# A change to a kernel

A Trainium2 kernel in Tile for eight cores. Each change is traced through the code before it is run; then its result is given, and at the end why.

## The inputs

From the reference program:

~~~python
D_MODEL = 2048
BATCH = 1
SEQ = 256
DEPTH = 2
PLE_DIM = 256
MIX_WIDTH = D_MODEL
DN_WIDTH = MIX_WIDTH // 2
HG_WIDTH = MIX_WIDTH - DN_WIDTH
DN_HEAD_DIM = 128
DN_HEADS = DN_WIDTH // DN_HEAD_DIM
HG_HEAD_DIM = 128
HG_HEADS = HG_WIDTH // HG_HEAD_DIM
CONV_WIDTH = 4
DN_CHUNK = 64
HG_CHUNK = 64
NORM_EPS = 1e-6
L2_EPS = 1e-6
SPLITS = (3 * DN_WIDTH, DN_WIDTH, DN_HEADS, DN_HEADS, HG_WIDTH, HG_WIDTH, HG_WIDTH, HG_WIDTH)
IN_WIDTH = sum(SPLITS)
kernel_name = "hybrid_gdn_hgrn2_parallel_heads"
_drawn_inputs = setup_float32
def setup_float32(seed: int = 0) -> dict:
    key = jax.random.key(0)
    ks = jax.random.split(key, 16)
    f32 = jnp.float32
    x = jax.random.normal(ks[0], (BATCH, SEQ, D_MODEL), f32)
    p = jax.random.normal(ks[1], (DEPTH, BATCH, SEQ, PLE_DIM), f32)
    norm_w = 1.0 + 0.02 * jax.random.normal(ks[2], (DEPTH, D_MODEL), f32)
    w_in = jax.random.normal(ks[3], (DEPTH, D_MODEL, IN_WIDTH), f32) * D_MODEL ** -0.5
    dn_conv_w = jax.random.normal(ks[4], (DEPTH, CONV_WIDTH, 3 * DN_WIDTH), f32) * CONV_WIDTH ** -0.5
    dn_A_log = jnp.log(jax.random.uniform(ks[5], (DEPTH, DN_HEADS), f32, 1.0, 16.0))
    dt = jnp.exp(jax.random.uniform(ks[6], (DEPTH, DN_HEADS), f32, np.log(1e-3), np.log(1e-1)))
    dn_dt_bias = dt + jnp.log(-jnp.expm1(-dt))
    dn_norm_w = 1.0 + 0.02 * jax.random.normal(ks[7], (DEPTH, DN_HEAD_DIM), f32)
    hg_lb_logits = 0.5 * jax.random.normal(ks[8], (DEPTH, HG_WIDTH), f32)
    hg_norm_w = 1.0 + 0.02 * jax.random.normal(ks[9], (DEPTH, HG_HEAD_DIM), f32)
    w_out = jax.random.normal(ks[10], (DEPTH, MIX_WIDTH, D_MODEL), f32) * MIX_WIDTH ** -0.5
    w_ple_up = jax.random.normal(ks[11], (DEPTH, PLE_DIM, D_MODEL), f32) * PLE_DIM ** -0.5
    w_ple_gate = jax.random.normal(ks[12], (DEPTH, D_MODEL, D_MODEL), f32) * D_MODEL ** -0.5
    final_norm_w = 1.0 + 0.02 * jax.random.normal(ks[13], (D_MODEL,), f32)
    return {"x": x, "p": p, "norm_w": norm_w, "w_in": w_in, "dn_conv_w": dn_conv_w,
            "dn_A_log": dn_A_log, "dn_dt_bias": dn_dt_bias, "dn_norm_w": dn_norm_w,
            "hg_lb_logits": hg_lb_logits, "hg_norm_w": hg_norm_w, "w_out": w_out,
            "w_ple_up": w_ple_up, "w_ple_gate": w_ple_gate, "final_norm_w": final_norm_w}
def setup_float32(seed=0):
    import zlib
    import numpy as np
    out = dict(_drawn_inputs(seed))
    spreads = {}
    factors = {'norm_w': 2.826,
     'dn_norm_w': 6.296,
     'hg_lb_logits': 3.452,
     'hg_norm_w': 6.043,
     'final_norm_w': 2.774}
    for name, (base, spread) in spreads.items():
        noise = np.random.default_rng([zlib.crc32(name.encode()), seed]).standard_normal(out[name].shape)
        drawn = base * np.exp(spread * noise) if base else spread * noise
        out[name] = __import__('jax').numpy.asarray(drawn.astype(out[name].dtype))
    for name, factor in factors.items():
        out[name] = (out[name] * factor).astype(out[name].dtype)
    return out
def setup_inputs():
    return {k: jnp.asarray(v).astype(jnp.bfloat16) for k, v in setup_float32(0).items()}
~~~

## The kernel

This version passes the check below. Parts that the changes do not touch are left out, as marked.

~~~python
from concourse import mybir
import concourse.bass as bass
import contextlib
F32 = mybir.dt.float32
BF = mybir.dt.bfloat16
I32 = mybir.dt.int32
ALU = mybir.AluOpType
ACT = mybir.ActivationFunctionType
ALL = ("core_a", "core_b", "hbm")
GROUPS = [list(range(8))]
EPS = 1e-6
SYNC = mybir.DependencyInfo(mybir.DependencyClass.Sync, mybir.DependencyReason.DATA)
# ... lines 13 to 22 left out
OFF = {"q": 0, "k": 1024, "v": 2048, "z": 3072, "hq": 4112, "hf": 5136, "hi": 6160, "hz": 7184}
LAT = 0.19
ET = mybir.EngineType
class Ev:
    def __init__(self, t=None):
        self.t = t
# ... lines 29 to 31 left out
class Sched:
# ... lines 33 to 36 left out
    def add(self, gen, prio=5, t=0.0):
# ... lines 38 to 59 left out
    def run(self):
        while self.threads:
            moved = True
            while moved:
                moved = False
                for th in list(self.threads):
# ... lines 66 to 86 left out
                    elif r[0] == "go":
# ... lines 88 to 92 left out
            cand = []
            for th in self.threads:
                if th.req[0] in self.clk:
                    s = self.start(th)
                    if s is not None:
                        cand.append((s, th.prio, th))
            assert cand, "schedule is stuck " + str([(t_.gen.__name__, t_.gen.gi_frame.f_lineno, t_.t, t_.req if t_.req[0] != "w" else "w") for t_ in self.threads])
            s0, _, first = min(cand, key=lambda c: (c[0], c[1]))
            e0 = first.req[0]
            s, _, th = min((c for c in cand if c[2].req[0] == e0 and c[0] <= s0 + (0.2 if e0 == "P" else 0.2)), key=lambda c: (c[1], c[0]))
            tok = None
            if len(th.req) > 2 and th.req[2] is not None:
                tok = Ev()
                self.rings[th.req[2]][1].append(tok)
            self.clk[e0] = s + th.req[1]
            th.t = s + th.req[1] + (th.req[3] if len(th.req) > 3 else LAT)
            self.step(th, tok)
def kernel(tc, ins, outs):
    nc = tc.nc
    ins = {k_: v_[tuple(slice(None) for _ in v_.shape)] for k_, v_ in ins.items()}
    with contextlib.ExitStack() as es:
        es.enter_context(
            tc.manual_schedule(
                engines={ET.PE, ET.Activation, ET.DVE, ET.Pool}
            )
        )
        build(tc, nc, ins, outs[0], es)
def build(tc, nc, ins, out, es):
    V, S, G, T = nc.vector, nc.scalar, nc.gpsimd, nc.tensor
    cst = es.enter_context(tc.sbuf_pool(name="cst", bufs=1))
    wp = es.enter_context(tc.sbuf_pool(name="wp", bufs=1))
    sb = es.enter_context(tc.sbuf_pool(name="sb", bufs=1))
    wk = es.enter_context(tc.sbuf_pool(name="wk", bufs=1))
    w2 = es.enter_context(tc.sbuf_pool(name="w2", bufs=2))
    pm = es.enter_context(tc.psum_pool(name="pm", bufs=1))
    pc = es.enter_context(tc.psum_pool(name="pc", bufs=2))
    pi = es.enter_context(tc.psum_pool(name="pi", bufs=2))
    pg = es.enter_context(tc.psum_pool(name="pg", bufs=2))
    sch = Sched({"mm": 4, "c": 2, "i": 2, "g": 2})
    acc = [pm.tile([128, 2, 256], F32, name=f"acc{b}") for b in range(2)]
    n_acc = [0]
    def mm_slot():
        i = n_acc[0]
        n_acc[0] += 1
        return acc[i % 2][:, (i // 2) % 2, :]
    S.preload_act_table_set("natural_log_exp_and_others")
    vec = sb.tile([48, 128], BF, name="vec")
    nc.sync.dma_start(out=vec[0:16, :], in_=ins["norm_w"][0].rearrange("(k p) -> k p", p=128))
    xs = sb.tile([128, 2, 2048], BF, name="xs", tag="b8a")
    x_ap = ins["x"][0].rearrange("(t p) d -> p t d", p=128)
    for t in range(2):
        nc.scalar.dma_start(out=xs[:, t, :], in_=x_ap[:, t, :])
    nc.sync.dma_start(out=vec[42:44, :], in_=ins["dn_norm_w"])
    nc.sync.dma_start(out=vec[44:46, :], in_=ins["hg_norm_w"])
    nc.sync.dma_start(out=vec[46:48, :], in_=ins["hg_lb_logits"])
    pid = nc.sync.partition_id()
# ... lines 149 to 155 stand in the diff
            W[l][nm] = wp.tile([128, 16, 144 if nm == "hf" else 128], BF, name=f"w{nm}{l}", tag=f"w{nm}")
        dst = W[l][nm][:, ks, 0:128]
        return nc.sync.dma_start(out=dst, in_=win[l][:, ks, bass.ds(pid * 128 + OFF[nm], 128)])
    def load_ba(l):
        return nc.sync.dma_start(out=W[l]["hf"][:, :, 128:144], in_=win[l][:, :, 4096:4112])
    def load_wide(which, l):
        src = ins["w_out" if which == "wo" else "w_ple_gate"]
        t_ = wp.tile([128, 16, 256], BF, name=f"{which}{l}", tag=which)
        (wo if which == "wo" else wg)[l] = t_
        return nc.sync.dma_start(out=t_[:], in_=src[l].rearrange("(k p) n -> p k n", p=128))
    pin = sb.tile([128, 2, 2, 256], BF, name="pin")
    def load_p(l):
        a = nc.sync.dma_start(out=pin[:, l, :, :], in_=ins["p"][l, 0].rearrange("(t p) d -> p t d", p=128))
        wu[l] = wp.tile([128, 2, 256], BF, name=f"wu{l}")
        b = nc.sync.dma_start(out=wu[l][:], in_=ins["w_ple_up"][l].rearrange("(k p) n -> p k n", p=128))
        return [a, b]
    def after(dmas, what):
        for d in dmas:
            tc.add_manual_dep(d.ins, what.ins.name, SYNC, reason="bulk load behind exchange")
    load_block(0, "k")
    nc.sync.dma_start(
        out=vec[16:40, :].unsqueeze(1),
        in_=ins["dn_conv_w"].rearrange("l t (c h d) -> (l t c) h d", c=3, d=128)[:, bass.ds(pid, 1), :],
    )
    nc.sync.dma_start(
        out=vec[40:42, :],
        in_=ins["norm_w"][1].rearrange("(k p) -> k p", p=128)[bass.ds(pid * 2, 2), :],
    )
    sc_in = sb.tile([128, 2, 2], BF, name="sc_in")
    nc.sync.dma_start(out=sc_in[:, 0, :], in_=ins["dn_A_log"].rearrange("l h -> h l").to_broadcast([128, 2]))
    nc.sync.dma_start(out=sc_in[:, 1, :], in_=ins["dn_dt_bias"].rearrange("l h -> h l").to_broadcast([128, 2]))
    xo = sb.tile([128, 2, 256], BF, name="xo")
    for nm in ("hf", "hq", "v", "q", "hi", "hz", "z"):
        load_block(0, nm)
        if nm == "hf":
            load_ba(0)
        if nm == "hq":
            nc.sync.dma_start(out=xo[:], in_=x_ap[:, :, bass.ds(pid * 256, 256)])
            load_p(0)
    load_wide("wo", 0)
    load_wide("wg", 0)
    load_block(1, "k")
    load_block(1, "hf")
    load_ba(1)
    fnw = sb.tile([128, 256], BF, name="fnw")
    ARR0 = {"k": 8.6, "hf": 12.5, "hq": 15.4, "v": 19.5, "q": 22.4, "hi": 25.3, "hz": 28.2, "z": 31.2}
    cc_ = cst.tile([128, 4], F32, name="cc_")
    V.memset(cc_[:, 0:1], 1.0)
    V.memset(cc_[:, 1:2], EPS)
    V.memset(cc_[:, 2:3], 128.0 * EPS * EPS)
    one_c, eps_c, epsq_c = cc_[:, 0:1], cc_[:, 1:2], cc_[:, 2:3]
    ones_bf = cst.tile([128, 128], BF, name="ones_bf")
    V.memset(ones_bf[:], 1.0)
    ones_f = cst.tile([128, 128], F32, name="ones_f")
    V.memset(ones_f[:], 1.0)
    o16_b = cst.tile([128, 128], BF, name="o16_b")
# ... lines 212 to 233 left out
    for nm in ("k", "q", "v"):
# ... lines 235 to 237 left out
    ss0 = sb.tile([128, 2], F32, name="ss0")
    sqj = sb.tile([128, 2048], BF, name="sqj", tag="Am")
    hT0 = sb.tile([128, 16, 256], BF, name="hT0", tag="b8b")
    nw0 = cst.tile([128, 16], F32, name="nw0")
    rcol0 = sb.tile([128, 2], F32, name="rcol0")
    ssh = sb.tile([128, 2, 2], F32, name="ssh")
    dgr = sb.tile([128, 2, 128], BF, name="dgr")
    ev_xn = [Ev(), Ev()]
    ge = sb.tile([128, 8, 128], BF, name="ge", tag="Qx")
# ... lines 247 to 254 left out
    h_in = sb.tile([128, 2, 256], F32, name="h_0")
    pT = sb.tile([128, 2, 2, 256], BF, name="pT")
    vpid = nc.vector.partition_id()
    ev_diag, ev_lm, ev_cm, ev_sc, ev_h0 = [Ev(), Ev()], Ev(), Ev(), Ev(), Ev()
    ev_hT = [Ev() for _ in range(4)]
# ... lines 260 to 266 left out
        tok = yield ("P", cost, tag)
# ... lines 268 to 277 left out
        tok = yield ("P", 0.1, "i")
# ... lines 279 to 283 left out
    def t_sq(t):
# ... lines 285 to 288 left out
        yield ("go", t_sqv(t, t0), 0)
        yield ("at", t0)
        yield ("A", 1.05)
        S.activation(sqj[:, 0:1024], xs[:, t, 0:1024], ACT.Square, accum_out=ssh[:, t, 0:1])
# ... lines 293 to 296 left out
        S.activation(rcol0[:, t : t + 1], ss0[:, t : t + 1], ACT.Ln, scale=1.0 / 2048, bias=eps_c)
        yield ("A", 0.1)
        S.activation(rcol0[:, t : t + 1], rcol0[:, t : t + 1], ACT.Exp, scale=-0.5)
# ... lines 300 to 304 left out
    ev_ss = [Ev(), Ev()]
    ev_rs0 = Ev()
    def t_sqv(t, t0):
# ... lines 308 to 311 left out
        V.scalar_tensor_tensor(
            sqj[:, 1024:2048], xs[:, t, 1024:2048], 1.0, xs[:, t, 1024:2048], op0=ALU.mult, op1=ALU.mult,
            accum_out=ssh[:, t, 1:2],
        )
        yield ("f", ev_ss[t])
    def t_xpose(t, q):
        yield ("w", ev_xn[t])
        pool, tag = ((pi, "i"), (pg, "g"))[q % 2]
        tok = yield ("P", 0.43, tag)
# ... lines 321 to 325 left out
        if q == 1 or (q == 3 and t == 0):
            for j in range(4):
                yield ("A", 0.25, None, 0.0)
                S.activation(
                    hT0[:, 4 * q + j, t * 128 : (t + 1) * 128], tp[:, j, :], ACT.Copy, scale=nw0[:, 4 * q + j : 4 * q + j + 1]
# ... lines 331 to 341 left out
    def t_vc():
        yield ("at", 8.8)
        tok = yield ("P", 0.1, "c")
# ... lines 345 to 355 left out
        yield ("go", t_diag3(), 12)
        yield ("go", t_diag2(), 4)
        yield ("go", t_lb(), 9)
    def t_diag2():
        for i in (0, 3, 6, 9, 2, 5, 8, 11):
            yield ("A", 0.29, None, 0.0)
            S.activation(diag[:, i, :], idb, ACT.Copy, scale=vc[:, 16 + i : 17 + i])
# ... lines 363 to 368 left out
    def t_lm():
# ... lines 370 to 374 left out
        V.tensor_tensor(lm[:, 0:7, :], ge[:, 0:7, :], ge[:, 1:8, :], op=ALU.subtract)
# ... lines 376 to 405 left out
    def t_lb():
# ... lines 407 to 410 left out
        V.tensor_scalar(lbt[:, 1:3], vc[:, 46:48], lbt[:, 0:1], None, op0=ALU.subtract)
# ... lines 412 to 422 left out
        tok = yield ("P", 0.3, "c")
# ... lines 424 to 428 left out
    def t_res():
        yield ("at", 21.0)
        for c in range(2):
# ... lines 432 to 436 left out
            S.activation(h_in[:, c, :], tp[:], ACT.Copy)
# ... lines 438 to 440 left out
    def layer(l):
        w = W[l]
        E = {}
        def ev(n):
            return E.setdefault(n, Ev())
        if l == 0:
# ... lines 447 to 449 left out
            E["rbc"] = E["rcol"] = Ev(0.0)
            h = h_in
            kgroups = [(list(range(4 * q, 4 * q + 4)), ev_hT[q]) for q in range(4)]
        else:
            evx = X["evx"]
            hk = [evx[:, :, k // 2, (k % 2) * 128 : (k % 2) * 128 + 128] for k in range(16)]
            hkt = [[hk[k][:, t, :] for t in range(2)] for k in range(16)]
            rbc = sb.tile([128, 256], F32, name="rbc1")
            rcol = sb.tile([128, 2], F32, name="rcol1")
            h = X["hn"]
        korder = list(range(16))
        evyb = sb.tile([128, 8, 256], BF, name=f"evyb{l}", tag="evyb")
        evya = sb.tile([128, 2, 8, 128], BF, name=f"evya{l}", tag="evya")
        evh = [sb.tile([128, 8, 256], BF, name=f"evh{l}{c}", tag=f"evh{c}") for c in range(2)]
# ... lines 464 to 471 left out
        else:
            X["open_a"] = open_a
        trig = {}
        def send(cc, slot, dst, src, key, delay=2.9, repeat="R p f -> S p R f"):
            inc = cc.remote_dma_broadcast_einops(dst, src, remote_sem=cc.sems[slot], repeat=repeat)
            trig[key] = cc.last_trigger
# ... lines 478 to 480 left out
        def part(nm, ps, ks, begin, end, skip=1, tt=None):
            n = 2 if tt is None else 3
            for i, k in enumerate(ks):
                if i % n == 0 and (i or skip):
                    last = i + n >= len(ks) and end
                    yield ("P", 0.225 if nm == "hf" else 0.2, None, LAT if last else 0.0)
# ... lines 487 to 491 left out
        def t_proj():
            blocks = ["k", "hf", "hq", "v", "q", "hi", "hz", "z"]
            for nm in blocks:
                if l == 0:
                    yield ("at", ARR0[nm])
                else:
                    yield ("w", X["arr"][nm])
                if l == 1 and nm in ("k", "hf"):
                    if nm == "k":
                        yield ("go", t_first("k"), 4)
                    else:
                        yield ("go", t_first("hf"), 5)
                        yield ("w", ev("first"))
                    continue
                if nm in ("hf", "hi"):
                    tok = yield ("P", 0.26, "c" if nm == "hf" else "mm", 0.0)
                    ps = hf_tile() if nm == "hf" else mm_slot().rearrange("p (a b) -> p a b", a=2)
                    yield from part(nm, ps, korder, True, True, 0, 0)
                    yield from part(nm, ps, korder, True, True, 1, 1)
                    yield ("go", (t_f if nm == "hf" else t_i)(ps, tok), PR[nm])
# ... lines 512 to 523 left out
                yield ("go", consume(nm, ps, tok), PR[nm])
            yield ("f", ev("proj"))
        def t_first(nm):
            yield ("w", X["x0"])
            if nm == "hf":
# ... lines 529 to 534 left out
            yield ("w", X["x1"])
            yield from part(nm, ps, korder, True, True, 1, 1)
            if nm == "k":
                yield ("go", consume("k", ps, tok), PR["k"])
            else:
                yield ("f", ev("first"))
                yield ("go", t_f(ps, tok), PR["hf"])
        PR = {"k": 1, "ba": 1, "q": 3, "hf": 2, "hi": 3, "hq": 2, "v": 3, "hz": 4, "z": 4}
        def consume(nm, ps, tok):
            if nm in ("k", "q", "v"):
                return t_conv(nm, ps, tok)
            if nm == "hq":
                return t_hq(ps, tok)
            return t_z(nm, ps, tok)
        def sigm(src, nm, tok=None, out=None):
            e = wk.tile([128, 256], F32, name=f"e_{nm}")
            yield ("A", 0.3)
            S.activation(e[:], src, ACT.Exp, scale=-1.0)
# ... lines 553 to 559 left out
            S.activation(out, e[:], ACT.Exp, scale=-1.0)
# ... lines 561 to 568 left out
        def t_conv(nm, ps, tok):
            xpad = xpads[nm]
            yield ("w", ev("rbc"))
            if l == 0:
                yield ("A", 0.3)
                S.activation(xpad[:, 3:259], ps[:], ACT.Copy)
# ... lines 575 to 591 left out
            if nm == "v":
# ... lines 593 to 597 left out
                for t in range(2):
                    yield ("A", 0.18, None, 0.0 if t == 0 else LAT)
                    S.activation(vt[:, t, :], vtp[:, t, :], ACT.Copy, scale=bcol[:, t : t + 1])
# ... lines 601 to 603 left out
            if nm == "q":
# ... lines 605 to 615 left out
                S.activation(sq[:], x_[:], ACT.Square, scale=0.128)
# ... lines 617 to 620 left out
            S.activation(sq[:], x_[:], ACT.Square)
# ... lines 622 to 626 left out
            S.activation(e[:], ssp[:], ACT.Ln, scale=1.0, bias=eps_c)
# ... lines 628 to 630 left out
            S.activation(r_[:], e[:], ACT.Exp, scale=-0.5)
# ... lines 632 to 637 left out
        def t_ba(ps, tok):
# ... lines 639 to 650 left out
            yield ("go", t_beta(), 1)
            yield from t_decay()
        def t_rms():
            yield ("w", X["b"])
            tok = yield ("P", 0.25, "g")
            rps = pg.tile([128, 258], F32, name="rps", tag="g")
            for t in range(2):
                T.matmul(
                    rps[:, 256 + t : 257 + t], X["evb"][:, t * 128 : (t + 1) * 128], o16_b[:, 0:1],
                    start=True, stop=True,
                )
            T.matmul(rps[:, 0:256], o16_b[:], X["evb"][:], start=True, stop=True)
            yield ("A", 0.1)
            S.activation(rcol[:], rps[:, 256:258], ACT.Ln, scale=1.0 / 2048, bias=eps_c)
            yield ("A", 0.36)
            S.activation(rbc[:], rps[:, 0:256], ACT.Ln, scale=1.0 / 2048, bias=eps_c)
            yield ("f", tok)
            yield ("A", 0.31, None, 0.0)
            S.activation(rbc[:], rbc[:], ACT.Exp, scale=-0.5)
            yield ("A", 0.1)
            S.activation(rcol[:], rcol[:], ACT.Exp, scale=-0.5)
            yield ("f", ev("rbc"), ev("rcol"))
        def t_beta():
            be = wk.tile([128, 2], F32, name="be")
            yield ("A", 0.1)
            S.activation(be[:], bac[:, :, 0], ACT.Exp, scale=-1.0)
# ... lines 677 to 681 left out
            S.activation(bcol[:], be[:], ACT.Exp, scale=-1.0)
# ... lines 683 to 697 left out
        def t_decay():
# ... lines 699 to 708 left out
            S.activation(ab[:], ab[:], ACT.Exp, scale=-1.0)
# ... lines 710 to 717 left out
            V.tensor_tensor(gh[:, 1, :], ab[:], gh[:, 0, :], op=ALU.subtract)
# ... lines 719 to 739 left out
            V.tensor_scalar(De[:, 0:256], sp[:, 0:256], scol[:, 0:1], 0.0, op0=ALU.subtract, op1=ALU.max)
            yield ("V", 0.2)
            V.tensor_scalar(De[:, 256:384], sp[:, 128:256], scol[:, 1:2], 0.0, op0=ALU.subtract, op1=ALU.max)
            yield ("f", tok)
            yield ("A", 0.5)
            S.activation(Dc[:], De[:], ACT.Exp, scale=nexpA[:, l : l + 1])
# ... lines 746 to 752 left out
        def t_at():
# ... lines 754 to 763 left out
            for t in range(2):
                yield ("go", t_inv(t), 0)
# ... lines 766 to 772 left out
        def t_inv(t):
            BT = wk.tile([128, 7, 128], BF, name=f"BT{t}")
            yield ("go", t_bt(t, BT), 0)
# ... lines 776 to 784 left out
            XY = w2.tile([128, 2, 128], BF, name=f"XY{t}")
            yield ("V", 0.14, None, 0.0)
            V.tensor_tensor(XY[:, 1, :], idb, BT[:, 0, :], op=ALU.add)
            yield ("A", 0.16)
            S.activation(XY[:, 0, :], tps[:], ACT.Copy)
            yield ("f", tok)
            for i in range(1, 7):
# ... lines 792 to 795 left out
                T.matmul(tps[:], BT[:, i, :], XY[:, 0, :], start=True, stop=True)
# ... lines 797 to 802 left out
                T.matmul(ups[:, 1, :], Tm[:], XY[:, 1, :], start=True, stop=True)
                if i < 6:
                    T.matmul(ups[:, 0, :], XY[:, 1, :], Tm[:], start=True, stop=True)
                nXY = w2.tile([128, 2, 128], BF, name=f"XY{t}")
                lo = 0 if i < 6 else 1
                yield ("A", 0.28 if i < 6 else 0.16)
                S.activation(nXY[:, lo:2, :], ups[:, lo:2, :], ACT.Copy)
                XY = nXY
                yield ("f", tok)
            Xf[t] = XY
            yield ("f", ev(f"X{t}"))
# ... lines 814 to 817 left out
        hq = wk.tile([128, 2, 128], BF, name="hq")
        EK = sb.tile([128, 2, 2, 8, 128], BF, name="EK", tag="b8a")
        EE, Kx = EK[:, 0], EK[:, 1]
        Qx = sb.tile([128, 2, 8, 128], BF, name="Qx", tag="Qx")
        Am = sb.tile([128, 2, 8, 128], BF, name="Am", tag="Am")
# ... lines 823 to 825 left out
        def t_f(ps, tok):
            yield ("go", t_ba(ps, tok2 := Ev()), 1)
            if l == 0:
                yield ("A", 0.3)
                S.activation(ef[:], ps[:, :, 0:128], ACT.Exp, scale=-1.0)
            else:
                yield ("w", ev("nrc"))
                for t in range(2):
                    yield ("A", 0.18, None, 0.0 if t == 0 else LAT)
                    S.activation(ef[:, t, :], ps[:, t, 0:128], ACT.Exp, scale=nrc[:, t : t + 1])
# ... lines 836 to 838 left out
        def t_i(ps, tok):
            if l == 0:
                yield ("A", 0.3)
                S.activation(hv[:], ps[:], ACT.Copy)
            else:
                yield ("w", ev("rcol"))
                for t in range(2):
                    yield ("A", 0.18, None, 0.0 if t == 0 else LAT)
                    S.activation(hv[:, t, :], ps[:, t, :], ACT.Copy, scale=rcol[:, t : t + 1])
# ... lines 848 to 856 left out
        def t_hf():
# ... lines 858 to 864 left out
            S.activation(sgf[:], l1[:], ACT.Exp, scale=-1.0)
# ... lines 866 to 868 left out
            if l == 1:
# ... lines 870 to 875 left out
                V.tensor_tensor(nh[:], l1[:], l2[:], op=ALU.subtract)
# ... lines 877 to 880 left out
            for t in range(2):
                for half in range(2):
                    yield ("go", t_ep(t, half), 2)
# ... lines 884 to 888 left out
            if l == 0:
                S.activation(hkk[:], ktp[:], ACT.Copy)
            else:
                S.activation(hkk[:], ktp[:], ACT.Copy, scale=lbp[:, 0:1])
            yield ("f", tok, ev("hkk"))
        def t_ep(t, half):
# ... lines 895 to 900 left out
            S.activation(EE[:, t, half * 4 : half * 4 + 4, :], ep[:], ACT.Exp, scale=-1.0)
            yield ("f", tok)
            left[f"E{t}"] -= 1
            if left[f"E{t}"] == 0:
                yield ("f", ev(f"E{t}"))
                yield ("go", t_qx(t), 2)
# ... lines 907 to 913 left out
        def t_hq(ps, tok):
# ... lines 915 to 922 left out
            yield from sigm(hqs[:], "hq", None, sg[:])
            yield ("V", 0.34)
            V.tensor_tensor(hq[:].rearrange("p t n -> p (t n)"), hqs[:], sg[:], op=ALU.mult)
            if l == 0:
                yield ("f", tok)
            yield ("f", ev("hq"))
        def t_qx(t):
            yield ("w", ev("hq"))
            yield ("V", 0.6)
            V.tensor_tensor(
                Qx[:, t], EE[:, t], hq[:, t, :].unsqueeze(1).to_broadcast([128, 8, 128]), op=ALU.mult
            )
            yield ("f", ev(f"Q{t}"))
        def t_am(t, half):
# ... lines 937 to 942 left out
            else:
# ... lines 944 to 946 left out
                T.matmul(ap_[:, 3, :], hkk[:, t, :], hq[:, t, :], start=True, stop=True)
# ... lines 948 to 952 left out
        def t_ax():
            yield ("w", ev("K0"), ev("Q1"))
            tok = yield ("P", 0.07, "g")
            xp_ = pg.tile([128, 128], F32, name="xp_", tag="g")
            T.matmul(xp_[:], Kx[:, 0, 4, :], Qx[:, 1, 7, :], start=True, stop=True)
            yield ("A", 0.16)
            S.activation(Ax[:], xp_[:], ACT.Copy)
            yield ("f", tok, ev("ax"))
        def t_oh():
            yield ("w", ev("am00"), ev("am01"), ev("am10"), ev("am11"), ev("ax"), ev("hv"))
            tok = yield ("P", 0.55, "g")
            oh = pg.tile([128, 256], F32, name="oh", tag="g")
            for i in range(8):
                T.matmul(oh[:, 0:128], hv[:, 0, :], Am[:, 0, i, :], start=i == 0, stop=i == 7)
            yield ("P", 0.6)
            for i in range(8):
                T.matmul(oh[:, 128:256], hv[:, 1, :], Am[:, 1, i, :], start=i == 0, stop=False)
            T.matmul(oh[:, 128:256], hv[:, 0, :], Ax[:], start=False, stop=True)
            yield from t_tail(oh, tok, "h", pg, "g")
        zg = {}
        def t_z(nm, ps, tok):
            which = "h" if nm == "hz" else "d"
            zi = ps
            if l == 1:
                zi = wk.tile([128, 256], F32, name=f"zs{nm}")
                yield ("w", ev("rbc"))
                yield ("V", 0.34)
                V.tensor_tensor(zi[:], ps[:], rbc[:], op=ALU.mult)
                yield ("f", tok)
            yield ("go", t_y(which, nm, zi, tok), 1 if nm == "z" else 0)
            yield ("w", ev("tab"))
            th = wk.tile([128, 256], F32, name=f"thz{nm}")
            yield ("A", 0.3)
            S.activation(th[:], zi[:], ACT.Tanh, scale=0.5)
            zg[nm] = th
            yield ("f", ev("t" + nm))
        def t_y(which, nm, zi, tok):
            wcol = (44 if nm == "hz" else 42) + l
            yield ("w", ev("on" + which))
            u = wk.tile([128, 256], F32, name=f"u{which}")
            yield ("V", 0.4)
            V.scalar_tensor_tensor(u[:], zi[:], vc[:, wcol : wcol + 1], on[which][:], op0=ALU.mult, op1=ALU.mult)
            yield ("w", ev("t" + nm))
            if l == 0:
                yield ("f", tok)
            if nm == "hz":
                y = wk.tile([128, 256], BF, name="yh")
                yield ("V", 0.34)
                V.scalar_tensor_tensor(y[:], zg[nm][:], 1.0, u[:], op0=ALU.add, op1=ALU.mult)
                send(AA["cc"], 0, evyb[:], y[:], "yb")
                yield ("fd", ev("yb"), 2.3)
                return
            y = wk.tile([128, 256], BF, name="yd")
            for t in range(2):
                ts = slice(t * 128, (t + 1) * 128)
                yield ("V", 0.2)
# ... lines 1009 to 1014 stand in the diff
            yield ("A", 0.31)
            S.activation(sq[:], o[:], ACT.Square)
            if which == "d":
                yield ("w", ev("sqq"))
            tk2 = yield ("P", 0.13 if which == "h" else 0.26, tag)
            ssq = pool.tile([128, 256], F32, name="ssq", tag=tag)
            if which == "d":
                T.matmul(ssq[:], ones_bf[:], sqq[0][:], start=True, stop=False)
            T.matmul(ssq[:], ones_bf[:], sq[:], start=which == "h", stop=True)
            ro = wk.tile([128, 256], F32, name=f"ro{which}")
            yield ("A", 0.36)
            S.activation(ro[:], ssq[:], ACT.Ln, scale=1.0 / 128, bias=eps_c if which == "h" else epsq_c)
            yield ("f", tk2)
            yield ("A", 0.31)
            S.activation(ro[:], ro[:], ACT.Exp, scale=-0.5)
            yield ("f", ev("ro" + which))
            on[which] = wk.tile([128, 256], F32, name=f"on{which}")
            yield ("V", 0.34)
            V.tensor_tensor(on[which][:], o[:], ro[:], op=ALU.mult)
            yield ("f", tok, ev("on" + which))
        def t_u():
            yield ("w", ev("X0"), ev("vt"))
            U = wk.tile([128, 2, 128], BF, name="U")
            tok = yield ("P", 0.07, "i")
            u0 = pi.tile([128, 128], F32, name="u0", tag="i")
            T.matmul(u0[:], Xf[0][:, 1, :], vt[:, 0, :], start=True, stop=True)
            yield ("V", 0.2)
            V.tensor_copy(U[:, 0, :], u0[:])
            yield ("f", tok)
            tok = yield ("P", 0.07, "i")
            u0 = pi.tile([128, 128], F32, name="u0", tag="i")
            T.matmul(u0[:], At[:, 128:256], U[:, 0, :], start=True, stop=True)
            r1 = wk.tile([128, 128], BF, name="r1")
            yield ("V", 0.2)
            V.tensor_tensor(r1[:], vt[:, 1, :], u0[:], op=ALU.add)
            yield ("f", tok)
            yield ("w", ev("X1"))
            tok = yield ("P", 0.07, "i")
            u0 = pi.tile([128, 128], F32, name="u0", tag="i")
            T.matmul(u0[:], Xf[1][:, 1, :], r1[:], start=True, stop=True)
            yield ("V", 0.2)
            V.tensor_copy(U[:, 1, :], u0[:])
            yield ("f", tok)
            yield ("w", ev("Pt"))
            tok = yield ("P", 0.26, "i")
            od = pi.tile([128, 256], F32, name="od", tag="i")
            T.matmul(od[:, 0:128], U[:, 0, :], Pt[:, 0:128], start=True, stop=True)
            T.matmul(od[:, 128:256], U[:, 0, :], Pt[:, 128:256], start=True, stop=False)
            T.matmul(od[:, 128:256], U[:, 1, :], Pt[:, 256:384], start=False, stop=True)
            yield from t_tail(od, tok, "d", pi, "i")
        uph = wk.tile([128, 2, 256], F32, name="uph")
        def t_up():
            yield ("at", 22.0 if l == 0 else 0.0)
            if l == 1:
                yield ("w", ev("X0"))
            for kk in range(2):
# ... lines 1071 to 1075 left out
                S.activation(pT[:, l, kk, :], tp[:], ACT.Copy)
                yield ("f", tok)
            for c in range(2):
                cs = slice(c * 128, (c + 1) * 128)
                tok = yield ("P", 0.26, "c")
                ups_ = pc.tile([128, 256], F32, name="upp", tag="c")
                for kk in range(2):
                    if l == 0:
                        T.matmul(ups_[:], wu[l][:, kk, cs], pT[:, l, kk, :], start=kk == 0, stop=kk == 1)
                    else:
                        T.matmul(ups_[:], pT[:, l, kk, cs], wu[l][:, kk, :], start=kk == 0, stop=kk == 1)
                yield ("A", 0.3)
                S.activation(uph[:, c, :], ups_[:], ACT.Copy, scale=0.5)
                yield ("f", tok)
            yield ("f", ev("up"))
        h1 = sb.tile([128, 2, 256], F32, name=f"h1_{l}", tag="h1")
        h2 = wk.tile([128, 2, 256], F32, name="h2")
        def t_out():
            yield ("w", ev("yb"), ev("proj"))
            for t in range(2):
                yield ("go", t_oy(t), 4 + 2 * t)
            for t in range(2):
                yield ("w", ev(f"ya{t}"), ev(f"oy{t}"))
                tok = yield ("P", 0.27, "mm", 0.0)
                ps = mm_slot().rearrange("p (c n) -> p c n", c=2)
                for c in range(2):
                    cs = slice(c * 128, (c + 1) * 128)
                    for R in range(8):
                        if R % 4 == 0 and (c or R):
                            yield ("P", 0.27, None, 0.0 if R < 4 else LAT)
                        T.matmul(ps[:, c, :], wo[l][:, R, cs], evya[:, t, R, :], start=R == 0, stop=R == 7)
                yield ("go", t_h(t, ps, tok), 0)
            yield ("f", ev("out"))
        def t_oy(t):
            ts = slice(t * 128, (t + 1) * 128)
            if t == 1:
                yield ("w", ev("oy0"))
            tok = yield ("P", 0.27, "mm", 0.0)
            ps = mm_slot().rearrange("p (c n) -> p c n", c=2)
            for c in range(2):
                cs = slice(c * 128, (c + 1) * 128)
                for R in range(8):
                    if R % 4 == 0 and (c or R):
                        yield ("P", 0.27, None, 0.0)
                    T.matmul(ps[:, c, :], wo[l][:, 8 + R, cs], evyb[:, R, ts], start=R == 0, stop=R == 7)
            yield ("f", ev(f"oy{t}"))
            yield ("go", t_hy(t, ps, tok), 1)
        def t_hy(t, ps, tok):
            ts = slice(t * 128, (t + 1) * 128)
            yield ("w", Ev(sch.clk["P"] + LAT))
            if l == 0:
                yield ("w", ev_h0)
            yield ("V", 0.34)
            V.tensor_tensor(h2[:, :, ts], ps, h[:, :, ts], op=ALU.add)
            yield ("f", ev(f"h2{t}"), tok)
        def t_h(t, ps, tok):
            ts = slice(t * 128, (t + 1) * 128)
            hb = wk.tile([128, 2, 128], BF, name=f"hb{t}")
            yield ("w", ev(f"h2{t}"))
            yield ("V", 0.34)
            V.tensor_tensor(hb[:], ps, h2[:, :, ts], op=ALU.add)
            send(AA["cc"], 3 + t, evh[t][:], hb[:].rearrange("p c n -> p (c n)"), f"h{t}")
            yield ("fd", ev(f"h{t}"), 2.4)
# ... lines 1139 to 1144 stand in the diff
            yield ("V", 0.34)
            V.tensor_tensor(h1[:, :, ts], ps, h2[:, :, ts], op=ALU.add)
            yield ("f", ev(f"hh{t}"), tok)
        B = {}
        def open_b():
            if l == 0:
                evx = sb.tile([128, 2, 8, 256], BF, name="evx", tag="b8b")
                evb = sb.tile([128, 256], BF, name="evb")
                X["evx"], X["evb"] = evx, evb
                shared = [evx[:], evb[:]]
            else:
                B["z"] = [sb.tile([128, 8, 258], BF, name=f"evz{t}") for t in range(2)]
                shared = [B["z"][0][:], B["z"][1][:]]
            B["ctx"] = tc.collective(replica_groups=GROUPS, shared_outs=shared, sems=3 if l == 0 else 2)
            B["cc"] = B["ctx"].__enter__()
        def t_tab():
            yield ("w", ev("roh"), ev("rod"))
            yield ("A", 1.3)
# ... lines 1163 to 1169 stand in the diff
            for t in range(2):
                yield ("w", ev(f"h{t}"))
                if l == 0:
                    tok = yield ("P", 0.0, "mm", 0.0)
                    ps = mm_slot().rearrange("p (c n) -> p c n", c=2)
                    for c in range(2):
                        cs = slice(c * 128, (c + 1) * 128)
                        for k in range(16):
                            if k % 4 == 0:
                                yield ("P", 0.27, None, 0.0 if k < 12 else LAT)
                            T.matmul(
                                ps[:, c, :], wg[l][:, k, cs],
                                evh[t][:, k // 2, (k % 2) * 128 : (k % 2) * 128 + 128], start=k == 0, stop=k == 15,
                            )
                    yield ("go", t_x(t, ps, tok), 0)
                else:
                    tok = yield ("P", 0.0, "mm", 0.0)
                    ps = mm_slot()
                    for k in range(16):
                        if k % 2 == 0:
                            yield ("P", 0.26, None, 0.0 if k < 14 else LAT)
                        T.matmul(
# ... lines 1192 to 1198 stand in the diff
            upw = wk.tile([128, 2, 256], F32, name="upw")
            hn = sb.tile([128, 2, 256], F32, name="h_1")
            sqn = wk.tile([128, 2, 256], BF, name="sqn")
            X["hn"] = hn
            hu = wk.tile([128, 2, 256], F32, name="hu")
            hws = [wk.tile([128, 2, 128], BF, name=f"hw{t}") for t in range(2)]
        def t_pre0():
            yield ("w", ev("up"))
            for c in range(2):
                yield ("A", 0.36)
                S.activation(upw[:, c, :], uph[:, c, :], ACT.Copy, scale=vc[:, 40 + c : 41 + c])
            for t in range(2):
                ts = slice(t * 128, (t + 1) * 128)
                yield ("w", ev(f"h2{t}"))
                yield ("V", 0.34)
                V.tensor_tensor(hu[:, :, ts], h2[:, :, ts], uph[:, :, ts], op=ALU.add)
                yield ("f", ev(f"hu{t}"))
        def t_pre(t, ps, tok):
            ts = slice(t * 128, (t + 1) * 128)
            yield ("w", ev(f"hu{t}"))
            yield ("V", 0.34)
            V.tensor_tensor(h1[:, :, ts], ps, hu[:, :, ts], op=ALU.add)
            yield ("f", tok)
            for c in range(2):
                yield ("A", 0.2)
                S.activation(huw[:, c, ts], h1[:, c, ts], ACT.Copy, scale=vc[:, 40 + c : 41 + c])
            yield ("f", ev(f"pre{t}"))
        def t_x(t, ps, tok):
            ts = slice(t * 128, (t + 1) * 128)
            th = wk.tile([128, 2, 128], F32, name=f"th{t}")
            yield ("A", 0.3)
            S.activation(th[:], ps, ACT.Tanh, scale=0.5)
            yield ("f", ev(f"th{t}"), tok)
            yield ("w", ev(f"pre{t}"))
            m_ = wk.tile([128, 2, 128], F32, name=f"m{t}")
            yield ("V", 0.34)
            V.tensor_tensor(m_[:], th[:], upw[:, :, ts], op=ALU.mult)
            yield ("V", 0.34)
            V.tensor_tensor(hws[t][:], m_[:], huw[:, :, ts], op=ALU.add)
            send(B["cc"], t, X["evx"][:, t], hws[t][:].rearrange("p c n -> p (c n)"), f"x{t}")
            yield ("fd", X[f"x{t}"], 2.35)
            yield ("go", t_hn(t, th), 3)
        def t_hn(t, th):
            ts = slice(t * 128, (t + 1) * 128)
            yield ("V", 0.34)
            V.tensor_tensor(hn[:, :, ts], th[:], uph[:, :, ts], op=ALU.mult)
            yield ("V", 0.34)
            V.tensor_tensor(hn[:, :, ts], hn[:, :, ts], h1[:, :, ts], op=ALU.add)
            yield ("A", 0.36)
            S.activation(sqn[:, :, ts], hn[:, :, ts], ACT.Square)
            yield ("f", ev(f"sq{t}"))
        def t_b():
            yield ("w", ev("sq0"), ev("sq1"))
            tok = yield ("P", 0.26, "g")
            bss = pg.tile([16, 256], F32, name="bss", tag="g")
            for c in range(2):
                T.matmul(bss[:], ones_bf[:, 0:16], sqn[:, c, :], start=c == 0, stop=c == 1)
            bsl = sb.tile([16, 256], BF, name="bsl")
            yield ("A", 0.3)
            S.activation(bsl[:], bss[:], ACT.Copy)
            yield ("f", tok, ev("bsl"))
            send(B["cc"], 2, X["evb"][:], bsl[:], "b", repeat="R p f -> S (R p) f")
# ... lines 1261 to 1273 stand in the diff
            of = sb.tile([128, 2, 8, 256], BF, name="of", tag="b8b")
        def t_hu():
            for t in range(2):
                yield ("w", ev(f"hh{t}"))
                tok = yield ("P", 0.3, "c")
                tp = pc.tile([128, 256], F32, name="tpf", tag="c")
                for c in range(2):
                    T.transpose(tp[:, c * 128 : (c + 1) * 128], h1[:, c, t * 128 : (t + 1) * 128], idf[:])
                yield ("w", ev("up"))
                yield ("V", 0.34)
                V.tensor_tensor(hu[:, t, :], tp[:], uph[:, t, :], op=ALU.add)
                yield ("f", tok, ev(f"hu{t}"))
        def t_fin(t, ps, tok):
            th = wk.tile([128, 256], F32, name=f"th{t}")
            yield ("A", 0.3)
            S.activation(th[:], ps[:], ACT.Tanh, scale=0.5)
            yield ("f", tok, ev(f"th{t}"))
            yield ("w", ev(f"hu{t}"), ev("up"))
            m_ = wk.tile([128, 256], F32, name=f"m{t}")
            yield ("V", 0.34)
            V.tensor_tensor(m_[:], th[:], uph[:, t, :], op=ALU.mult)
# ... lines 1295 to 1317 stand in the diff
            S.activation(sst[:], sst[:], ACT.Exp, scale=-0.5)
            yield ("go", t_fin_a(t, evz, sst), 0)
            yield ("V", 0.8)
            V.tensor_scalar(of[:, t, 0:5, :], evz[:, 0:5, 0:256], sst[:], None, op0=ALU.mult)
            yield ("f", ev(f"ov{t}"))
        def t_fin_a(t, evz, sst):
            yield ("A", 0.8)
            S.activation(of[:, t, 5:8, :], evz[:, 5:8, 0:256], ACT.Copy, scale=sst[:])
            yield ("w", ev(f"ov{t}"))
            (nc.sync if t == 0 else nc.scalar).dma_start(
                out=out[0, t * 128 : (t + 1) * 128, :], in_=of[:, t].rearrange("p r n -> p (r n)")
            )
        if l == 0:
            sch.add(t_nw(), 0)
            sch.add(t_fill(pc, "c", [], [], 6.5), 20)
            for t in range(2):
                sch.add(t_sq(t), 0)
            for t in range(2):
                for q in range(4):
                    sch.add(t_xpose(t, q), 1)
            sch.add(t_vc(), 1)
            sch.add(t_sc(), 4)
            sch.add(t_lm(), 4)
            sch.add(t_cm(), 8)
            sch.add(t_res(), 3)
        t0 = 0.0
        sch.add(t_proj(), 5, t0)
        sch.add(t_nrc(), 1, t0)
        if l == 1:
            sch.add(t_rms(), 0, t0)
        sch.add(t_at(), 0, t0)
        sch.add(t_u(), 0, t0)
        for t in range(2):
            for half in range(2):
                sch.add(t_am(t, half), 2, t0)
        sch.add(t_ax(), 2, t0)
        sch.add(t_oh(), 1, t0)
        sch.add(t_up(), 3 if l == 0 else 7, t0)
        sch.add(t_out(), 4, t0)
        sch.add(t_tab(), 0, t0)
        if l == 1:
            sch.add(t_tab2(), 0, t0)
            for g in X["late"]:
                sch.add(g(), 0, t0)
        sch.add(t_gate(), 4, t0)
        sch.add(t_fill(pg, "g", [ev("proj"), ev("onh"), ev("ond")], [ev("ya0")]), 20, t0)
        sch.add(t_fill(pg, "g", [ev("out")], [ev("h0")]), 20, t0)
        if l == 0:
            sch.add(t_pre0(), 3, t0)
            X["late"] = [t_b, t_tab2]
            sch.add(t_fill(pg, "g", [ev("gate")], [X["x0"]]), 20, t0)
        else:
            sch.add(t_hu(), 3, t0)
# ... lines 1371 to 1376 stand in the diff
~~~

## The check

Each version is built for the chip and then run in the instruction-level simulator with its race detector on. The run must end, and the outputs must be finite and agree with the reference within bounds. A version can fail by a data race, a semaphore race, a deadlock, NaN or inf, wrong values, a read of memory that it has not written, or a refusal by the build. The simulator fills memory that was never written with NaN and refuses most reads of bytes that still belong to an earlier tile. Tile gives a tile its slot at its first write; tiles of one tag take their slots in the order in which the code first writes them, while other ready work may be reordered; a deadlock over slots is found when the kernel is built.

## Change 1, to the kernel above

~~~diff
--- before.py
+++ after.py
@@ -149,7 +149,7 @@
     W = [dict() for _ in range(2)]
     wo, wg, wu = [None] * 2, [None] * 2, [None] * 2
     win = [ins["w_in"][l].rearrange("(k p) n -> p k n", p=128) for l in range(2)]
-    HALF = {0: slice(0, 16, 2), 1: slice(1, 16, 2), None: slice(0, 16)}
+    HALF = {0: slice(0, 8), 1: slice(8, 16), None: slice(0, 16)}
     def load_block(l, nm, half=None):
         ks = HALF[half]
         if nm not in W[l]:
@@ -1009,6 +1009,8 @@
                 V.scalar_tensor_tensor(y[:, ts], zg["z"][:, ts], 1.0, u[:, ts], op0=ALU.add, op1=ALU.mult)
                 send(AA["cc"], 1 + t, evya[:, t], y[:, ts], f"ya{t}")
                 yield ("fd", ev(f"ya{t}"), 2.0 if t == 0 else 2.5)
+                if l == 0 and t == 1:
+                    after([load_block(1, "hq", 0)], trig["ya1"])
         on = {}
         def t_tail(o, tok, which, pool, tag):
             sq = wk.tile([128, 256], BF, name=f"osq{which}")
@@ -1139,6 +1141,8 @@
             if t == 1:
                 AA["ctx"].__exit__(None, None, None)
                 open_b()
+                if l == 0:
+                    after([load_block(1, "hq", 1)], trig["h1"])
             yield ("go", (t_pre if l == 0 else t_h1)(t, ps, tok), 0)
         def t_h1(t, ps, tok):
             ts = slice(t * 128, (t + 1) * 128)
@@ -1163,7 +1167,7 @@
             S.preload_act_table_set("exp_and_others")
             yield ("f", ev("tab"))
         def t_tab2():
-            yield ("w", *([ev("bsl")] if l == 0 else [ev("th0"), ev("th1")]))
+            yield ("w", *([ev("bsl")] if l == 0 else [ev("sqf0"), ev("sqf1")]))
             yield ("A", 1.3)
             S.preload_act_table_set("natural_log_exp_and_others")
         def t_gate():
@@ -1192,7 +1196,7 @@
                             ps[:], evh[t][:, k // 2, (k % 2) * 128 : (k % 2) * 128 + 128], wg[l][:, k, :],
                             start=k == 0, stop=k == 15,
                         )
-                    yield ("go", t_fin(t, ps, tok), 0)
+                    yield ("go", t_fin(t, ps, tok), t)
             yield ("f", ev("gate"))
         if l == 0:
             huw = wk.tile([128, 2, 256], F32, name="huw")
@@ -1261,13 +1265,13 @@
             yield ("fd", X["b"], 2.4)
             B["ctx"].__exit__(None, None, None)
             X["open_a"]()
-            d = [load_block(1, nm) for nm in ("hq", "v", "q", "hi", "hz", "z")]
+            d = [load_block(1, nm) for nm in ("v", "q", "hi", "hz", "z")]
             d += [load_wide("wo", 1)] + load_p(1) + [load_wide("wg", 1)]
             d.append(
                 nc.sync.dma_start(out=fnw[:], in_=ins["final_norm_w"].unsqueeze(0).to_broadcast([128, 256]))
             )
             after(d, trig["b"])
-            for nm, off in (("hq", 4.0), ("v", 6.9), ("q", 9.8), ("hi", 12.7), ("hz", 15.6), ("z", 18.5)):
+            for nm, off in (("v", 5.7), ("q", 8.6), ("hi", 11.5), ("hz", 14.4), ("z", 17.3)):
                 X["arr"][nm].t = X["b"].t - 2.4 + off
         if l == 1:
             hu = sb.tile([128, 2, 256], F32, name="hut")
@@ -1295,23 +1299,19 @@
             yield ("V", 0.34)
             V.tensor_tensor(m_[:], m_[:], hu[:, t, :], op=ALU.add)
             zo = wk.tile([128, 258], BF, name=f"zo{t}")
-            ssf = wk.tile([128, 1], F32, name=f"ssf{t}")
             jq = wk.tile([128, 256], F32, name=f"jq{t}", tag=f"th{t}")
             yield ("A", 0.4)
-            S.activation(jq[:], m_[:], ACT.Square, accum_out=ssf[:])
+            S.activation(jq[:], m_[:], ACT.Square, accum_out=zo[:, 256:258].bitcast(F32))
+            yield ("f", ev(f"sqf{t}"))
             yield ("V", 0.34)
             V.tensor_tensor(zo[:, 0:256], m_[:], fnw[:], op=ALU.mult)
-            yield ("V", 0.07)
-            V.tensor_copy(zo[:, 256:257], ssf[:])
-            yield ("V", 0.07)
-            V.tensor_tensor(zo[:, 257:258], ssf[:], zo[:, 256:257], op=ALU.subtract)
             evz = B["z"][t]
             send(B["cc"], t, evz[:], zo[:], f"z{t}")
             yield ("fd", ev(f"zz{t}"), 2.6)
             yield ("w", ev(f"zz{t}"))
             sst = wk.tile([128, 1], F32, name=f"sst{t}")
             yield ("V", 0.1)
-            V.tensor_reduce(sst[:], evz[:, :, 256:258], op=ALU.add, axis=mybir.AxisListType.XY)
+            V.tensor_reduce(sst[:], evz[:, :, 256:258].bitcast(F32), op=ALU.add, axis=mybir.AxisListType.XY)
             yield ("A", 0.1)
             S.activation(sst[:], sst[:], ACT.Ln, scale=1.0 / 2048, bias=eps_c)
             yield ("A", 0.1)
@@ -1371,6 +1371,6 @@
         sch.run()
         if l == 1:
             B["ctx"].__exit__(None, None, None)
-    X = {"x0": Ev(), "x1": Ev(), "b": Ev(), "arr": {n: Ev(0.0 if n in ("k", "hf") else None) for n in ("k", "q", "hf", "hi", "hq", "v", "hz", "z")}}
+    X = {"x0": Ev(), "x1": Ev(), "b": Ev(), "arr": {n: Ev(0.0 if n in ("k", "hf", "hq") else None) for n in ("k", "q", "hf", "hi", "hq", "v", "hz", "z")}}
     layer(0)
     layer(1)
~~~

### Trace

1. Hunks in order.
   - `HALF` becomes contiguous: `slice(0, 8)` and `slice(8, 16)`.
   - `t_y` gains a load of half 0 of layer 1's `hq` weight behind `trig["ya1"]` (tag `whq`, sync queue).
   - `t_h` gains half 1 behind `trig["h1"]`, after `open_b()`.
   - `t_tab2` in layer 1 waits on `sqf0`/`sqf1`.
   - `t_fin` gets priority `t`.
   - `t_b` no longer loads `hq`, and the `arr` offsets move.
   - `t_fin` writes its sum of squares through `zo[:, 256:258].bitcast(F32)`; `ssf` and two Vector ops go, and the reduce reads `evz[:, :, 256:258]` as F32.
   - `X["arr"]["hq"]` starts at 0.0.

2. Do the halves cover the weight? Half 0 writes `W[1]["hq"][:, 0:8, 0:128]` from `win[1][:, 0:8, ...]`; half 1 writes rows 8 to 15. First k 0, middle k 7 and 8, last k 15: each is written once, with the same index on source and destination. The first call finds `nm not in W[l]` and makes the tile [128, 16, 128]; the second finds it present. Calls with half None still take all 16. The cover is complete.

3. Is the `whq` slot free when half 0 is emitted? The pool has bufs=1, so W[1]["hq"] follows W[0]["hq"]. The old tile's readers are layer 0's `hq` matmuls, which `t_proj` emits third in `["k", "hf", "hq", "v", "q", "hi", "hz", "z"]`. `ya1` is sent in the `d` branch of `t_y`, created by `consume("z", ...)`, the eighth block. All old readers are therefore emitted before the new first write, and the write waits for their release. No old reader is left behind the new tile.

4. Are the manual dependencies well formed? `send(AA["cc"], 1 + t, ..., f"ya{t}")` sets `trig["ya1"]` before the added `after` at t == 1. `send(AA["cc"], 3 + t, ..., f"h{t}")` sets `trig["h1"]` before the t == 1 branch. `load_block` returns the DMA instruction, and `after` takes a list. The second dependency names a trigger of a context already exited, as `after(d, trig["b"])` does; its instruction was emitted earlier, so the edge points backward.

5. Can the sync queue block itself? Order there, as traced: layer 0 loads, layer 1's `k` and `hf` loads (with `load_ba(1)`), `hq` half 0 (waits for ya1's trigger), half 1 (waits for h1's trigger), then the loads behind b. The ya1 send needs `y` from the `d` path, whose layer 0 weights were queued earlier. The h1 send needs `hb`, hence `evya`, `evyb` and `wo`, also queued earlier. Neither trigger needs a load standing behind it. No cycle shows.

6. Does layer 1 read W[1]["hq"] after both loads are emitted? `t_y` and `t_h` of layer 0 are threads of layer 0's `sch.run()`, which loops while threads remain. Only `t_b` and `t_tab2` are carried over by `X["late"]`. So both loads stand in the program before `layer(1)`, and the readers take the data dependency. `Ev(0.0)` steers only the schedule; a late DMA is covered by Tile's waits.

7. Does an earlier `hq` block reach `evx` too early or stick the schedule? `t_proj` passes `yield ("w", ev("first"))` before it reaches `hq`, and `first` is fired after hf's second half, which waited on `X["x1"]`. So `hq` reads `evx` behind k and hf on the same engine. Its bank slot may be held until the norm is known: `t_rms` waits on `X["b"]` and takes tag g, `t_b` takes tag g, and `hq` does not show g as its tag. Lines 512 to 523, with its exact tile, are left out. From what is printed, `t_b` can still run and release it.

8. Could the earlier `hq` share a bank with an open accumulation? `acc[i % 2][:, (i // 2) % 2, :]` puts slots 0 and 2 in one 2 KiB bank, and the Trainium skill's PSUM page says a `first_mm` clears bits of the whole bank on the quadrants written. `t_first("k")` has priority 4 against 5 for hf, both freed at x1, so k finishes first. The next mm slot after k's would also be the other bank. No printed line leaves a group open in hq's bank.

9. Is the accumulator operand legal? `zo` is [128, 258] BF; columns 256:258 start at byte 512, four-byte aligned, and become one F32. The SBUF page asks only for alignment to the element size. ScalarE writes bytes 512 to 515, VectorE writes 0 to 511 from `m_` times `fnw`: disjoint, and every byte of `zo` is written before `send`.

10. Does the float survive the exchange? Source and destination are both BF, so the four bytes travel uncast. A low half can look like a bf16 NaN when its exponent bits are all ones; does anything interpret it? `t_fin_a` and the `tensor_scalar` read only `0:256`, and the reduce reads 256:258 as F32. No compute reads the halves as bf16. Whether the simulator looks at copied bits is not shown.

11. The reduce: `evz` is [128, 8, 258]; the slice [128, 8, 2] becomes [128, 8, 1] F32 with step 129 and start element 128, integers both. XY sums eight values into `sst` [128, 1], F32. For R = 0, 4, 7 the F32 elements are 128, 644, 1031, all within 8 × 129 = 1032. The former high plus low pair gave the same total less precisely.

12. Do the removed ops carry off a wait? `tensor_copy(zo[:, 256:257], ssf[:])` tied `send` to ACT's Square through VectorE. Now `send` reads `zo`, written by ACT directly, and Tile tracks that tile's write.

13. `t_tab2`: `sqf{t}` is fired in layer 1's `t_fin` after each Square, under the same `ev`; layer 0 takes `bsl`. The wait of `t = 0` on its own exchange does not hold the Square of `t = 1`, so both events arrive. Should Ln come before the preload, the ScalarE page says a back-end pass loads the needed set. Priority `t` only reorders.

14. Forecast: no certain fault stands. The riskiest new access is the F32 accumulator inside `zo`, closed by the aligned bytes 512 to 515 and the matching F32 view in the reduce. Residual risk lies in bit patterns copied as bf16 and in the omitted `hq` tile lines. A pass is expected.

Verdict before the run: it passes the check (chance of passing: 77 in 100).

### Result

The version produced NaN or inf.

~~~text
concourse.bass_interp.WorkerFailure: Worker process crashed during simulation: 3 (exit code 1), 4 (exit code 1)
Worker 3 raised bass_rust.NonfiniteError: zo0_1963 has 1 nan elements, 0.0030281007751937986%
(The other workers' errors are in this exception's `raised`, and on stderr.)
~~~

## Trying a fix

Worker 3 reports `zo0_1963` with 1 NaN element, 0.0030281 percent: one of 128 × 258 = 33024 BF elements. Worker 4's message is not shown. Step 10 raised the bit patterns and left them open. Change 1 writes the Square's sum through `accum_out=zo[:, 256:258].bitcast(F32)`. Column 256 is the low half of an F32; its bits 7 to 14 can all be ones, which in BF means NaN or inf. `send` then reads all of `zo` as BF. The removed pair held two finite BF values. The repair lets the exchange see the sum as F32 on both sides. F32 tiles do this for `zo` and `evz`: their other words pair two BF products, and the upper one's finite exponent keeps the word finite. Both `t` share these lines.

~~~diff
--- before.py
+++ after.py
@@ -1158,5 +1158,5 @@
                 shared = [evx[:], evb[:]]
             else:
-                B["z"] = [sb.tile([128, 8, 258], BF, name=f"evz{t}") for t in range(2)]
+                B["z"] = [sb.tile([128, 8, 129], F32, name=f"evz{t}") for t in range(2)]
                 shared = [B["z"][0][:], B["z"][1][:]]
             B["ctx"] = tc.collective(replica_groups=GROUPS, shared_outs=shared, sems=3 if l == 0 else 2)
@@ -1299,11 +1299,11 @@
             yield ("V", 0.34)
             V.tensor_tensor(m_[:], m_[:], hu[:, t, :], op=ALU.add)
-            zo = wk.tile([128, 258], BF, name=f"zo{t}")
+            zo = wk.tile([128, 129], F32, name=f"zo{t}")
             jq = wk.tile([128, 256], F32, name=f"jq{t}", tag=f"th{t}")
             yield ("A", 0.4)
-            S.activation(jq[:], m_[:], ACT.Square, accum_out=zo[:, 256:258].bitcast(F32))
+            S.activation(jq[:], m_[:], ACT.Square, accum_out=zo[:, 128:129])
             yield ("f", ev(f"sqf{t}"))
             yield ("V", 0.34)
-            V.tensor_tensor(zo[:, 0:256], m_[:], fnw[:], op=ALU.mult)
+            V.tensor_tensor(zo[:, 0:128].bitcast(BF), m_[:], fnw[:], op=ALU.mult)
             evz = B["z"][t]
             send(B["cc"], t, evz[:], zo[:], f"z{t}")
@@ -1312,5 +1312,5 @@
             sst = wk.tile([128, 1], F32, name=f"sst{t}")
             yield ("V", 0.1)
-            V.tensor_reduce(sst[:], evz[:, :, 256:258].bitcast(F32), op=ALU.add, axis=mybir.AxisListType.XY)
+            V.tensor_reduce(sst[:], evz[:, :, 128:129], op=ALU.add, axis=mybir.AxisListType.XY)
             yield ("A", 0.1)
             S.activation(sst[:], sst[:], ACT.Ln, scale=1.0 / 2048, bias=eps_c)
@@ -1319,9 +1319,9 @@
             yield ("go", t_fin_a(t, evz, sst), 0)
             yield ("V", 0.8)
-            V.tensor_scalar(of[:, t, 0:5, :], evz[:, 0:5, 0:256], sst[:], None, op0=ALU.mult)
+            V.tensor_scalar(of[:, t, 0:5, :], evz[:, 0:5, 0:128].bitcast(BF), sst[:], None, op0=ALU.mult)
             yield ("f", ev(f"ov{t}"))
         def t_fin_a(t, evz, sst):
             yield ("A", 0.8)
-            S.activation(of[:, t, 5:8, :], evz[:, 5:8, 0:256], ACT.Copy, scale=sst[:])
+            S.activation(of[:, t, 5:8, :], evz[:, 5:8, 0:128].bitcast(BF), ACT.Copy, scale=sst[:])
             yield ("w", ev(f"ov{t}"))
             (nc.sync if t == 0 else nc.scalar).dma_start(
~~~

Each row stays 516 bytes and the same bytes travel, so slots, counts and space do not change. Every F32 word sent is finite, and every BF view covers only products. The new risk is `bitcast(BF)` on an F32 slice, which must double the last dimension and the outer step of 129; the kernel prints only the opposite direction. A race from the earlier `hq` could still have been hidden. A pass is likely. Chance of passing: 85 in 100.

The patched version passed the check.

The run confirms that the F32 tiles and the widening `bitcast(BF)` build and pass; which instruction's read raised the error is not shown, and the patched version was not run on a chip. The bytes sent are the same as before, so the patch only quiets the check: the sum is now declared as the F32 that it is, and the product pairs are declared F32 too, which passes because each pair's upper half is finite. It gives up no part of the change and no overlap. No run tested the `hq` and `t_tab2` hunks alone.

## Why change 1 failed

A raw float32 word laid over two bf16 elements is two finite bf16 values only by luck: about one pattern in 256 of its lower half has all eight exponent bits set. That follows from the two formats. Before the change, the rounded sum and its residual were genuine bf16 values.

On a chip only the checker objects: the failing version reads columns 256:258 of `evz` only as F32, and its copy is BF to BF, without a cast.

The trace in hindsight. Step 10 asked the right question and stopped short. It left open whether bits that nobody computes on as bf16 are still judged as bf16, and the forecast went on as if they were not. Yet `send(B["cc"], t, evz[:], zo[:], f"z{t}")` reads the whole BF tile, and the check lists "NaN or inf" among the failures without limiting it to the outputs.

The step also put no number on it: 2 tiles × 128 partitions × 8 cores give 2,048 raw low halves, and at one in 256, if their bits are evenly spread, about eight would be non-finite. That count would have made the residual risk in step 14 the leading risk.

Step 9 closed on alignment and step 11 on offsets; both counts hold, but neither bears on the dtype under which the tile is read. Step 14 then named this very access as the riskiest and called it closed; that conclusion was false. The patched version passed, so the check found no second fault behind the first.

To carry over. When a change packs raw float32 bits into a bf16 tile, check every read made in the declared dtype, copies and sends included, and count how many low halves could form an all-ones exponent.
